# A change to a kernel

A Trainium2 kernel in Tile for eight cores. Each change is traced through the code before it is run; then its result is given, and at the end why.

## The inputs

From the reference program:

~~~python
D_MODEL = 1024
BATCH = 1
SEQ = 256
DEPTH = 2
D_CONV_A = 512
CONV_A_WIDTH = 3
D_CONV_B = 512
CONV_B_WIDTH = 31
N_HEADS = 16
HEAD_DIM = 64
D_ATTN = N_HEADS * HEAD_DIM
BLOCK_Q = 128
N_GROUPS = 4
EXPERTS_PER_GROUP = 8
N_EXPERTS = N_GROUPS * EXPERTS_PER_GROUP
TOP_K = 2
D_EXPERT = 512
ROW_CHUNK = 256
LN_EPS = 1e-5
DEEPNORM_ALPHA = (2 * DEPTH) ** 0.25
DEEPNORM_BETA = (8 * DEPTH) ** -0.25
N_EVEN = (DEPTH + 1) // 2
N_ODD = DEPTH // 2
D_IN_EVEN = 3 * D_CONV_A + 2 * D_CONV_B
D_MIX_EVEN = D_CONV_A + D_CONV_B
kernel_name = "hybrid_conv_stickbreak_hmoe_deepnorm"
~~~

The reference program's inputs, by name, type and shape, before any split over the cores:

~~~text
x: bfloat16 [1, 256, 1024]
even_w_in: bfloat16 [1, 1024, 2560]
even_conv_a: bfloat16 [1, 3, 512]
even_conv_b_w: bfloat16 [1, 31, 512]
even_conv_b_bias: bfloat16 [1, 512]
even_norm_b_g: bfloat16 [1, 512]
even_norm_b_b: bfloat16 [1, 512]
even_w_out: bfloat16 [1, 1024, 1024]
odd_w_qkv: bfloat16 [1, 1024, 3072]
odd_w_o: bfloat16 [1, 1024, 1024]
ln_mix_g: bfloat16 [2, 1024]
ln_mix_b: bfloat16 [2, 1024]
ln_ffn_g: bfloat16 [2, 1024]
ln_ffn_b: bfloat16 [2, 1024]
router_group_w: bfloat16 [2, 1024, 4]
router_group_b: bfloat16 [2, 4]
router_expert_w: bfloat16 [2, 1024, 32]
router_expert_b: bfloat16 [2, 32]
expert_w_up: bfloat16 [2, 32, 1024, 1024]
expert_w_down: bfloat16 [2, 32, 512, 1024]
~~~

## The kernel

This version passes the check below.

~~~python
import concourse.bass as bass
from concourse import mybir
AX = ("core_a", "core_b", "hbm")
BF = mybir.dt.bfloat16
F32 = mybir.dt.float32
U32 = mybir.dt.uint32
ALU = mybir.AluOpType
ACTF = mybir.ActivationFunctionType
ALPHA = 4.0 ** 0.25
EPS = 1e-5
C = 48
W = 256 - C
HOLD = {"rs1": 51, "ag1": 57, "w1": 81}
def input_shard_spec():
    return {
        "even_conv_a": (None, None, AX),
        "even_conv_b_w": (None, None, AX),
        "even_conv_b_bias": (None, AX),
        "even_norm_b_g": (None, AX),
        "even_norm_b_b": (None, AX),
        "odd_w_o": (None, AX, None),
        "expert_w_up": (None, AX, None, None),
        "expert_w_down": (None, AX, None, None),
    }
def kernel(tc, ins, outs):
    nc = tc.nc
    SYNC = mybir.DependencyInfo(mybir.DependencyClass.Sync, mybir.DependencyReason.DATA)
    G = [list(range(8))]
    V, S, P, T = nc.vector, nc.scalar, nc.gpsimd, nc.tensor
    import contextlib
    es = contextlib.ExitStack()
    with es:
        es.enter_context(tc.manual_schedule(engines={mybir.EngineType.Activation, mybir.EngineType.PE, mybir.EngineType.DVE, mybir.EngineType.SP}))
        cpool = es.enter_context(tc.sbuf_pool(name="cpool", bufs=1))
        wpool = es.enter_context(tc.sbuf_pool(name="wpool", bufs=12))
        xpool = es.enter_context(tc.sbuf_pool(name="xpool", bufs=2))
        psA = es.enter_context(tc.psum_pool(name="psA", bufs=4))
        psU = es.enter_context(tc.psum_pool(name="psU", bufs=2))
        psD = es.enter_context(tc.psum_pool(name="psD", bufs=2))
        def table(name):
            d = S.preload_act_table_set(name)
            tc.keep_in_program_order(d)
        def ct(shape, dt, name):
            return cpool.tile(shape, dt, name=name)
        def tmp(shape, dt, name):
            return xpool.tile(shape, dt, name=name, tag="t1k", bufs=6)
        def bank(kind, dt=F32):
            n = 512 if dt == F32 else 1024
            if kind == "A":
                return psA.tile([128, n], dt, name="bankA")
            if kind == "U":
                return psU.tile([128, n], dt, name="bankU")
            return psD.tile([128, n], dt, name="bankD")
        def warm(n, kind="D"):
            ps = bank(kind)
            for _ in range(n):
                T.matmul(ps[:], zer[:, 0:128], zer[:], start=True, stop=True)
        zer = ct([128, 512], BF, "zer")
        V.memset(zer[:], 0.0)
        identf = ct([128, 128], F32, "identf")
        P.memset(identf[:], 0.0)
        P.affine_select(out=identf[:], in_=identf[:], compare_op=ALU.not_equal, fill=1.0, base=0,
                        pattern=[[-1, 128]], channel_multiplier=1)
        identb = ct([128, 128], BF, "identb")
        V.tensor_copy(identb[:], identf[:])
        ones = ct([128, 128], BF, "ones")
        V.memset(ones[:], 1.0)
        umask = ct([128, 128], BF, "umask")
        P.affine_select(out=umask[:], in_=ones[:], compare_op=ALU.is_gt, fill=0.0, base=0,
                        pattern=[[1, 128]], channel_multiplier=-1)
        x = ins["x"][0]
        xb = cpool.tile([128, 2, 1024], BF, name="xb", tag="xb")
        prm = ct([37, 64], BF, "prm")
        nc.sync.dma_start(out=xb[:, 0, :], in_=x[0:128, :])
        nc.sync.dma_start(out=xb[:, 1, :], in_=x[128:256, :])
        nc.scalar.dma_start(out=prm[0:31, :], in_=ins["even_conv_b_w"][0])
        nc.scalar.dma_start(out=prm[31:34, :], in_=ins["even_conv_a"][0])
        nc.scalar.dma_start(out=prm[34:35, :], in_=ins["even_conv_b_bias"][:])
        nc.scalar.dma_start(out=prm[35:36, :], in_=ins["even_norm_b_g"][:])
        nc.scalar.dma_start(out=prm[36:37, :], in_=ins["even_norm_b_b"][:])
        table("silu_and_others")
        chunks = []
        def paced(out, in_, dist=4):
            d = nc.sync.dma_start(out=out, in_=in_)
            if len(chunks) >= dist:
                tc.add_manual_dep(d.ins, chunks[-dist].ins.name, SYNC, reason="pace")
            chunks.append(d)
        def hold(k, d):
            if k in HOLD:
                tc.add_manual_dep(chunks[HOLD[k]].ins, d.ins.name, SYNC, reason="hold")
        wup = {}
        wdn = {}
        def load_expert(l, e):
            src = ins["expert_w_up"][l, e].rearrange("(k p) n -> p k n", p=128)
            for hf in range(2):
                if (l, e, hf) == (0, 0, 0):
                    t = wfirst
                else:
                    t = wpool.tile([128, 4, 1024], BF, name="wch")
                for kk in range(4):
                    if (l, e, hf, kk) == (0, 0, 0, 0):
                        continue
                    paced(t[:, kk, :], src[:, 4 * hf + kk, :])
                wup[l, e, hf] = t
        def load_down(l, e):
            t = wpool.tile([128, 4, 1024], BF, name="wch")
            for kk in range(4):
                paced(t[:, kk, :], ins["expert_w_down"][l, e, 128 * kk:128 * kk + 128, :])
            wdn[l, e] = t
        def load_layer(l):
            for q in range(2):
                load_expert(l, 2 * q)
                load_expert(l, 2 * q + 1)
                load_down(l, 2 * q)
                load_down(l, 2 * q + 1)
        wfirst = wpool.tile([128, 4, 1024], BF, name="wch")
        paced(wfirst[:, 0, :], ins["expert_w_up"][0, 0, 0:128, :])
        pid = nc.sync.partition_id()
        pidv = nc.vector.partition_id()
        win = cpool.tile([128, 8, 7, 64], BF, name="win", tag="winq")
        win_src = ins["even_w_in"][0].rearrange("(k p) (s c) -> p k s c", p=128, c=512)
        for s, slot in ((4, 2), (3, 0), (1, 4), (2, 6), (0, 5)):
            nc.sync.dma_start(out=win[:, :, slot, :], in_=win_src[:, :, s, bass.ds(pid * 64, 64)])
        lnp = cpool.tile([4, 8, 256], BF, name="lnp", tag="lnp")
        for n, nm in enumerate(["ln_mix_g", "ln_mix_b", "ln_ffn_g", "ln_ffn_b"]):
            P.dma_start(out=lnp[:, 2 * n:2 * n + 2, :], in_=ins[nm].rearrange("l (j c) -> j l c", j=4))
        rgb = ct([8, 2, 128, 4], BF, "rgb")
        P.dma_start(out=rgb[:].rearrange("k l p n -> k l (p n)"), in_=ins["router_group_w"].rearrange("l (k p) n -> k l (p n)", p=128))
        reb = [wpool.tile([8, 128, 32], BF, name="wch") for l in range(2)]
        for l in range(2):
            P.dma_start(out=reb[l][:].rearrange("k p n -> k (p n)"), in_=ins["router_expert_w"][l].rearrange("(k p) n -> k (p n)", p=128))
        rbb = ct([1, 2, 36], BF, "rbb")
        P.dma_start(out=rbb[:, :, 0:4], in_=ins["router_group_b"][:, :].unsqueeze(0))
        P.dma_start(out=rbb[:, :, 4:36], in_=ins["router_expert_b"][:, :].unsqueeze(0))
        wout = ct([128, 1024], BF, "wout")
        wout_src = ins["even_w_out"][0].rearrange("(s r) n -> s r n", s=2)
        nc.sync.dma_start(out=wout[0:64, :], in_=wout_src[1, bass.ds(pid * 64, 64), :])
        nc.sync.dma_start(out=wout[64:128, :], in_=wout_src[0, bass.ds(pid * 64, 64), :])
        load_layer(0)
        wat = {}
        def load_attn():
            wqkv = cpool.tile([128, 8, 3, 128], BF, name="wqkv", tag="winq")
            wqkv_src = ins["odd_w_qkv"][0].rearrange("(k p) (s c) -> p k s c", p=128, c=1024)
            for s in range(3):
                paced(wqkv[:, :, s, :], wqkv_src[:, :, s, bass.ds(pid * 128, 128)])
            wo = ct([128, 1024], BF, "wo")
            paced(wo[:], ins["odd_w_o"][0])
            wat[0], wat[1] = wqkv, wo
        linc = ct([128, 128], BF, "linc")
        V.tensor_scalar(out=linc[:], in0=umask[:], scalar1=-1.0, scalar2=1.0, op0=ALU.mult, op1=ALU.add)
        mbig = ct([128, 128], BF, "mbig")
        V.tensor_scalar(out=mbig[:], in0=linc[:], scalar1=30000.0, scalar2=None, op0=ALU.mult)
        mneg = ct([128, 128], BF, "mneg")
        V.tensor_scalar(out=mneg[:], in0=linc[:], scalar1=-30000.0, scalar2=None, op0=ALU.mult)
        m16 = ct([128, 16], F32, "m16")
        V.tensor_reduce(out=m16[:], in_=identf[:].rearrange("p (r u) -> p u r", u=16), axis=mybir.AxisListType.X, op=ALU.add)
        sel = ct([128, 2, 32], BF, "sel")
        V.memset(sel[:], 0.0)
        for i in range(2):
            V.tensor_copy(sel[:, i, 16 * i:16 * i + 16], m16[:])
        m32 = ct([128, 32], F32, "m32")
        V.tensor_reduce(out=m32[:], in_=identf[:].rearrange("p (j t) -> p t j", t=32), axis=mybir.AxisListType.X, op=ALU.add)
        blk = ct([128, 1, 4, 32], F32, "blk")
        for n, sg in enumerate([1.0]):
            V.tensor_scalar(out=blk[:, n, :, :], in0=m32[:].unsqueeze(1).to_broadcast([128, 4, 32]),
                            scalar1=sg / 1024.0, scalar2=None, op0=ALU.mult)
        ej = ct([4, 4, 32], BF, "ej")
        V.tensor_copy(ej[:], identf[0:4, 0:4].unsqueeze(2).to_broadcast([4, 4, 32]))
        iotaC = ct([128, C], F32, "iotaC")
        P.iota(iotaC[:], pattern=[[1, C]], base=-1000, channel_multiplier=0, allow_small_or_imprecise_dtypes=True)
        iota32 = ct([32, 32], F32, "iota32")
        P.iota(iota32[:], pattern=[[1, 32]], base=0, channel_multiplier=0, allow_small_or_imprecise_dtypes=True)
        onef = ct([1, 32], F32, "onef")
        V.memset(onef[:], 1.0)
        mhalf = ct([128, 2], F32, "mhalf")
        V.memset(mhalf[:], -0.5)
        r_st = ct([128, 8, 4], F32, "r_st")
        r_rs = [[ct([128, 2, 512], BF, "r_rs%d%d" % (n, hf)) for hf in range(2)] for n in range(2)] * 2
        r_ag = [ct([128, 8, 256], BF, "r_ag%d" % n) for n in range(2)] * 2
        r_w = [ct([128, 2, 4], F32, "r_w%d" % n) for n in range(2)]
        allr = [r_st[:]] + [t[:] for t in r_rs[0] + r_rs[1] + r_ag[:2] + r_w]
        with tc.collective(replica_groups=G, shared_outs=allr, sems=16) as cc:
            nsem = [0]
            def xchg(dst, src, **kw):
                k = nsem[0]
                nsem[0] += 1
                inc = cc.remote_dma_broadcast_einops(dst, src, remote_sem=cc.sems[k], **kw)
                cc.wait_inc(cc.sems[k], inc, acquire=[dst])
            def rs(n, send, hf):
                xchg(r_rs[n][hf][:].rearrange("p i d -> p (i d)"), send[:].rearrange("p i d -> p (i d)"),
                     rearrange="R (S u) f -> S (R u) f", sizes={"u": 16})
            def ag(n, src):
                xchg(r_ag[n][:], src[:], repeat="R (q u) c -> S (R u) q c", sizes={"q": 8, "u": 16})
            def agt(xn):
                ps = bank("U", BF)
                for h in range(2):
                    T.transpose(ps[:, 128 * h:128 * h + 128], xn[:, 128 * h:128 * h + 128], identb[:])
                xnT = ct([128, 256], BF, "xnT")
                hold("ag1", V.tensor_copy(xnT[:], ps[:, 0:256]))
                xchg(r_ag[1][:], xnT[:], repeat="R p f -> S p R f")
            def sum_partials(n):
                ps = bank("U")
                for j in range(4):
                    for i in range(2):
                        T.matmul(ps[32 * j:32 * j + 32, 0:256], sel[:, i, :], r_rs[n][j // 2][:, i, 256 * (j % 2):256 * (j % 2) + 256],
                                 start=(i == 0), stop=(i == 1), tile_position=(0, 32 * j))
                return ps
            def deepnorm(ps, resid, gi, tag, last=False, l=None, w1=2):
                z = tmp([128, 256], F32, "z" + tag)
                st = ct([128, 2], F32, "st" + tag)
                V.scalar_tensor_tensor(out=z[:], in0=resid[:], scalar=ALPHA, in1=ps[:, 0:256], op0=ALU.mult, op1=ALU.add,
                                       accum_out=st[:, 0:1])
                junk = tmp([128, 256], F32, "jk" + tag)
                S.activation(out=junk[:], in_=z[:], func=ACTF.Square, accum_out=st[:, 1:2])
                if l is not None:
                    tp = bank("U")
                    for h in range(2):
                        T.transpose(tp[:, 128 * h:128 * h + 128], z[:, 128 * h:128 * h + 128], identf[:])
                    zt = tmp([128, 2, 128], F32, "zt" + tag)
                    S.copy(zt[:].rearrange("p h t -> p (h t)"), tp[:, 0:256])
                if l is None:
                    warm(w1)
                pst = bank("U")
                T.matmul(pst[:, 0:2], blk[:, 0].rearrange("p j t -> p (j t)"), st[:], start=True, stop=True)
                ms = ct([128, 2], F32, "ms" + tag)
                V.tensor_copy(ms[:], pst[:, 0:2])
                var = ct([128, 1], F32, "var" + tag)
                V.scalar_tensor_tensor(out=var[:], in0=ms[:, 0:1], scalar=ms[:, 0:1], in1=ms[:, 1:2], op0=ALU.mult, op1=ALU.subtract)
                lv = ct([128, 1], F32, "lv" + tag)
                S.activation(out=lv[:], in_=var[:], func=ACTF.Ln, bias=EPS, scale=-1.0)
                rstd = ct([128, 1], F32, "rstd" + tag)
                S.activation(out=rstd[:], in_=lv[:], func=ACTF.Exp, scale=-0.5)
                t1 = tmp([128, 256], F32, "t1" + tag)
                V.scalar_tensor_tensor(out=t1[:], in0=z[:], scalar=ms[:, 0:1], in1=lnv[:, gi], op0=ALU.subtract, op1=ALU.mult)
                xn = ct([128, 256], BF, "xn" + tag)
                V.scalar_tensor_tensor(out=xn[:], in0=t1[:], scalar=rstd[:], in1=lnv[:, gi + 2], op0=ALU.mult, op1=ALU.add)
                if l is not None:
                    lp = bank("U")
                    for h in range(2):
                        for j in range(4):
                            T.matmul(lp[0:32, 0:36], zt[:, h, 32 * j:32 * j + 32], rws[:, 2 * j + h, l, :],
                                     start=(h == 0 and j == 0), stop=(h == 1 and j == 3))
                    router(l, lp, ms, rstd, xn)
                xf = None
                if not last:
                    xf = ct([128, 256], F32, "xf" + tag)
                    V.scalar_tensor_tensor(out=xf[:], in0=t1[:], scalar=rstd[:], in1=lnv[:, gi + 2], op0=ALU.mult, op1=ALU.add)
                return xn, xf
            def router(l, lp, ms, rstd, xn):
                tg = "r%d" % l
                ag(2 * l, xn)
                lt = ct([32, 36], F32, "lt" + tg)
                V.scalar_tensor_tensor(out=lt[:], in0=sW[:, l, :], scalar=ms[0:32, 0:1], in1=lp[0:32, 0:36], op0=ALU.mult, op1=ALU.add)
                lg = ct([32, 36], F32, "lg" + tg)
                V.scalar_tensor_tensor(out=lg[:], in0=lt[:], scalar=rstd[0:32], in1=cW[:, l, :], op0=ALU.mult, op1=ALU.add)
                gm = ct([32, 1], F32, "gm" + tg)
                V.tensor_reduce(out=gm[:], in_=lg[:, 0:4], axis=mybir.AxisListType.X, op=ALU.max)
                pen = ct([32, 4], F32, "pen" + tg)
                V.tensor_scalar(out=pen[:], in0=lg[:, 0:4], scalar1=gm[:], scalar2=-1e30, op0=ALU.is_lt, op1=ALU.mult)
                em = ct([32, 4, 8], F32, "em" + tg)
                V.tensor_tensor(out=em[:], in0=lg[:, 4:36].rearrange("p (g e) -> p g e", g=4),
                                in1=pen[:].unsqueeze(2).to_broadcast([32, 4, 8]), op=ALU.add)
                gs = ct([32, 4], F32, "gs" + tg)
                V.tensor_scalar(out=gs[:], in0=lg[:, 0:4], scalar1=gm[:], scalar2=None, op0=ALU.subtract)
                ge = ct([32, 4], F32, "ge" + tg)
                gsum = ct([32, 1], F32, "gsum" + tg)
                S.activation(out=ge[:], in_=gs[:], func=ACTF.Exp, accum_out=gsum[:])
                emf = em[:].rearrange("p g e -> p (g e)")
                e8 = ct([32, 8], F32, "e8" + tg)
                V.max(out=e8[:], in_=emf)
                es_ = ct([32, 32], F32, "es" + tg)
                V.tensor_scalar(out=es_[:], in0=emf, scalar1=e8[:, 0:1], scalar2=None, op0=ALU.subtract)
                pe = ct([32, 32], F32, "pe" + tg)
                S.activation(out=pe[:], in_=es_[:], func=ACTF.Exp)
                table("silu_and_others")
                ws = ct([32, 32], F32, "ws" + tg)
                s2 = ct([32, 1], F32, "s2" + tg)
                V.scalar_tensor_tensor(out=ws[:], in0=emf, scalar=e8[:, 1:2], in1=pe[:], op0=ALU.is_ge, op1=ALU.mult, accum_out=s2[:])
                den = ct([32, 1], F32, "den" + tg)
                V.tensor_tensor(out=den[:], in0=s2[:], in1=gsum[:], op=ALU.mult)
                rec = ct([32, 1], F32, "rec" + tg)
                V.reciprocal(out=rec[:], in_=den[:])
                wg = ct([32, 32], F32, "wg" + tg)
                hold("w%d" % l, V.tensor_scalar(out=wg[:], in0=ws[:], scalar1=rec[:], scalar2=None, op0=ALU.mult))
                xchg(r_w[l][:], wg[:], rearrange="R (i u) (S e) -> S (R u) i e", sizes={"u": 16, "e": 4, "i": 2, "S": 8})
                if l == 0:
                    prep0(1)
                    prep2(2)
                    prep2(3)
                    prep3(1, P)
                    prep4(1)
                else:
                    warm(8)
            def evac(dst, src, k):
                if k % 2 == 0:
                    return V.tensor_copy(dst, src)
                return S.copy(dst, src)
            def overflow(l, xa, posm, wlf, acc):
                W2 = W // 2
                buf = cpool.tile([128, 3584], BF, name="ovbuf", tag="winq")
                y2 = cpool.tile([128, 2, 512], BF, name="ovy", tag="xb")
                xg2 = buf[:, 0:8 * W].rearrange("p (k c) -> p k c", k=8)
                h2 = buf[:, 8 * W:12 * W].rearrange("p (f c) -> p f c", f=4)
                sm2 = buf[:, 12 * W:14 * W].rearrange("p (i c) -> p i c", i=2)
                sw2 = buf[:, 14 * W:16 * W].rearrange("p (i c) -> p i c", i=2)
                io = tmp([128, 256], F32, "ovio")
                P.iota(io[:], pattern=[[1, 256]], base=C - 1000, channel_multiplier=0, allow_small_or_imprecise_dtypes=True)
                ds = bass.ds
                with tc.For_i(0, 4) as e:
                    for i in range(2):
                        V.tensor_scalar(out=sm2[:, i], in0=io[:, 0:W], scalar1=posm[:, ds(e + 4 * i, 1)], scalar2=None, op0=ALU.is_equal)
                        V.tensor_scalar(out=sw2[:, i], in0=sm2[:, i], scalar1=wlf[:, ds(e + 4 * i, 1)], scalar2=None, op0=ALU.mult)
                    with tc.For_i(0, 4) as j:
                        ps = bank("D")
                        for kk in range(2):
                            for i in range(2):
                                T.matmul(ps[:, 256 * kk:256 * kk + W], xa[:, ds(2 * j + i, 1), 128 * kk:128 * kk + 128].rearrange("p o c -> p (o c)"),
                                         sm2[:, i], start=(i == 0), stop=(i == 1))
                        V.tensor_copy(xg2[:, ds(2 * j, 2), :], ps[:].rearrange("p (k c) -> p k c", k=2)[:, :, 0:W])
                    with tc.For_i(0, 4) as m:
                        wst = cpool.tile([128, 8, 2, 128], BF, name="ovw", tag="lnp")
                        for g in range(2):
                            P.dma_start(out=wst[:, :, g, :], in_=ins["expert_w_up"][l, ds(e, 1), :, ds(512 * g + 128 * m, 128)].rearrange("o (k p) n -> p (o k) n", p=128))
                        ps = bank("U")
                        for g in range(2):
                            for k in range(8):
                                T.matmul(ps[:, 256 * g:256 * g + W], wst[:, k, g, :], xg2[:, k], start=(k == 0), stop=(k == 7))
                        sg = tmp([128, 256], F32, "ovsg")
                        S.activation(out=sg[:, 0:W], in_=ps[:, 0:W], func=ACTF.Silu)
                        V.tensor_tensor(out=h2[:, ds(m, 1), :].rearrange("p o c -> p (o c)"), in0=sg[:, 0:W], in1=ps[:, 256:256 + W], op=ALU.mult)
                    st2 = tmp([128, 2, 2, 128], BF, "ovst")
                    pt = bank("U", BF)
                    for s in range(2):
                        for i in range(2):
                            T.transpose(pt[0:W2, 256 * s + 128 * i:256 * s + 128 * i + 128], sw2[:, i, W2 * s:W2 * s + W2], identb[:])
                    V.tensor_copy(st2[0:W2].rearrange("p s i t -> p (s i t)"), pt[0:W2, 0:512])
                    for n in range(2):
                        wst = cpool.tile([128, 4, 512], BF, name="ovw", tag="lnp")
                        P.dma_start(out=wst[:], in_=ins["expert_w_down"][l, ds(e, 1), :, 512 * n:512 * n + 512].rearrange("o (f p) n -> p (o f) n", p=128))
                        for s in range(2):
                            ps = bank("D")
                            for f in range(4):
                                T.matmul(ps[0:W2, :], h2[:, f, W2 * s:W2 * s + W2], wst[:, f, :], start=(f == 0), stop=(f == 3))
                            V.tensor_copy(y2[0:W2, s, :], ps[0:W2, :])
                        for i in range(2):
                            for s in range(2):
                                T.matmul(acc[i][n][:], st2[0:W2, s, i, :], y2[0:W2, s, :], start=False, stop=True, skip_group_check=True)
            def moe(l, xa):
                tg = "m%d" % l
                wl = r_w[l]
                wlf = wl[:].rearrange("p i e -> p (i e)")
                mask = ct([128, 8], BF, "mask" + tg)
                V.tensor_scalar(out=mask[:], in0=wlf, scalar1=0.0, scalar2=None, op0=ALU.is_gt)
                pp = bank("U")
                T.matmul(pp[:, 0:8], umask[:], mask[:], start=True, stop=True, skip_group_check=True)
                T.matmul(pp[:, 4:8], ones[:], mask[:, 0:4], start=False, stop=True, skip_group_check=True)
                for i in range(2):
                    T.matmul(pp[:, 8:12], ones[:], mask[:, 4 * i:4 * i + 4], start=False, stop=(i == 1), skip_group_check=True)
                posm = ct([128, 8], F32, "posm" + tg)
                V.scalar_tensor_tensor(out=posm[:], in0=mask[:], scalar=-1000.0, in1=pp[:, 0:8], op0=ALU.mult, op1=ALU.add)
                sm = xpool.tile([128, 8, C], BF, name="sm", bufs=1)
                sw = xpool.tile([128, 8, C], BF, name="sw", bufs=1)
                smv = sm[:].rearrange("p (i q b) c -> p q i b c", i=2, q=2)
                posv = posm[:].rearrange("p (i q b) -> p q i b", i=2, q=2)
                for q in range(2):
                    for i in range(2):
                        V.tensor_tensor(out=smv[:, q, i], in0=iotaC[:].unsqueeze(1).to_broadcast([128, 2, C]),
                                        in1=posv[:, q, i].unsqueeze(2).to_broadcast([128, 2, C]), op=ALU.is_equal)
                cnti = ct([1, 1], mybir.dt.int32, "cnti" + tg)
                V.tensor_reduce(out=cnti[:], in_=pp[0:1, 8:12], axis=mybir.AxisListType.X, op=ALU.max)
                P.tensor_tensor(out=sw[:], in0=sm[:], in1=wlf.unsqueeze(2).to_broadcast([128, 8, C]), op=ALU.mult)
                xg = []
                for q in range(2):
                    t = xpool.tile([128, 8, 2 * C], BF, name="xg")
                    for hf in range(2):
                        ps = bank("A")
                        for kk in range(4):
                            k = 4 * hf + kk
                            j, h = k // 2, k % 2
                            for i in range(2):
                                T.matmul(ps[:, 2 * C * kk:2 * C * kk + 2 * C], xa[:, 2 * j + i, 128 * h:128 * h + 128],
                                         sm[:, 4 * i + 2 * q:4 * i + 2 * q + 2, :].rearrange("p e c -> p (e c)"),
                                         start=(i == 0), stop=(i == 1))
                        evac(t[:, 4 * hf:4 * hf + 4, :].rearrange("p k c -> p (k c)"), ps[:, 0:8 * C], hf)
                    xg.append(t)
                swt = []
                def selt(q):
                    ps = bank("U", BF)
                    for i in range(2):
                        T.transpose(ps[0:2 * C, 128 * i:128 * i + 128],
                                    sw[:, 4 * i + 2 * q:4 * i + 2 * q + 2, :].rearrange("p e c -> p (e c)"), identb[:])
                    t = xpool.tile([2 * C, 2, 128], BF, name="swt")
                    V.tensor_copy(t[:].rearrange("p i t -> p (i t)"), ps[0:2 * C, 0:256])
                    swt.append(t)
                hs = {}
                ups = {}
                def up(e, hf):
                    q, b = e // 2, e % 2
                    if hf == 0:
                        ups[e] = bank("U")
                    ps = ups[e]
                    w = wup[l, e, hf]
                    for m in range(8):
                        for kk in range(4):
                            T.matmul(ps[:, C * m:C * m + C], w[:, kk, 128 * m:128 * m + 128],
                                     xg[q][:, 4 * hf + kk, C * b:C * b + C], start=(hf == 0 and m == 0 and kk == 0),
                                     stop=(hf == 1 and kk == 3), skip_group_check=True)
                    if hf == 1:
                        sg = xpool.tile([128, 4 * C], F32, name="sg")
                        S.activation(out=sg[:], in_=ps[:, 0:4 * C], func=ACTF.Silu)
                        h = xpool.tile([128, 4, C], BF, name="h", bufs=3)
                        V.tensor_tensor(out=h[:].rearrange("p f c -> p (f c)"), in0=sg[:], in1=ps[:, 4 * C:8 * C], op=ALU.mult)
                        hs[e] = h
                dn = {}
                def down(e):
                    q, b = e // 2, e % 2
                    if b == 0:
                        dn[q] = [bank("D"), bank("D")]
                    w = wdn[l, e]
                    for fk in range(4):
                        for dk in range(8):
                            ps = dn[q][dk // 4]
                            o = 2 * C * (dk % 4) + C * b
                            T.matmul(ps[:, o:o + C], w[:, fk, 128 * dk:128 * dk + 128], hs[e][:, fk, :],
                                     start=(b == 0 and fk == 0 and dk % 4 == 0), stop=(fk == 3), skip_group_check=True)
                        if e == 3 and fk < 3:
                            warm(1, "U")
                def ytev(q):
                    t = xpool.tile([128, 8, 2 * C], BF, name="yt")
                    for hf in range(2):
                        evac(t[:, 4 * hf:4 * hf + 4, :].rearrange("p k c -> p (k c)"), dn[q][hf][:, 0:8 * C], hf)
                    return t
                def ytr(t, kind):
                    y = xpool.tile([2 * C, 2, 512], BF, name="y")
                    for n in range(2):
                        ps = bank(kind, BF)
                        for dk in range(4):
                            T.transpose(ps[0:2 * C, 128 * dk:128 * dk + 128], t[:, 4 * n + dk, :], identb[:])
                        evac(y[:, n, :], ps[0:2 * C, 0:512], n)
                    return y
                acc = []
                def comb(q, y, n):
                    for i in range(2):
                        T.matmul(acc[i][n][:], swt[q][:, i, :], y[:, n, :], start=(q == 0), stop=(q == 1))
                up(0, 0)
                up(0, 1)
                selt(0)
                selt(1)
                up(1, 0)
                up(1, 1)
                down(0)
                up(2, 0)
                up(2, 1)
                down(1)
                yt0 = ytev(0)
                up(3, 0)
                y0 = ytr(yt0, "D")
                up(3, 1)
                acc += [[bank("A") for n in range(2)] for i in range(2)]
                down(2)
                down(3)
                yt1 = ytev(1)
                comb(0, y0, 0)
                y1 = ytr(yt1, "U")
                comb(0, y0, 1)
                for n in range(2):
                    comb(1, y1, n)
                rv = nc.values_load(cnti[0:1, 0:1], engines=[mybir.EngineType.PE, mybir.EngineType.Activation, mybir.EngineType.DVE, mybir.EngineType.Pool, mybir.EngineType.SP])
                with tc.If(rv > C, preferred_fallthrough_block=False):
                    overflow(l, xa, posm, wlf, acc)
                if l == 0:
                    load_attn()
                    load_layer(1)
                for n in range(2):
                    send = xpool.tile([128, 2, 512], BF, name="send")
                    for i in range(2):
                        d = evac(send[:, i, :], acc[i][n][:], i)
                    rs(2 * l + 1, send, n)
                if l == 0:
                    hold("rs1", d)
            warm(7)
            xT = cpool.tile([128, 8, 256], BF, name="xT", tag="xT")
            for g in range(4):
                ps = bank("A", BF)
                for kk in range(2):
                    k = 2 * g + kk
                    for a in range(2):
                        T.transpose(ps[:, 256 * kk + 128 * a:256 * kk + 128 * a + 128], xb[:, a, 128 * k:128 * k + 128], identb[:])
                evac(xT[:, 2 * g:2 * g + 2, :].rearrange("p k t -> p (k t)"), ps[:, 0:512], g)
                if g % 2 == 0:
                    V.tensor_copy(win[:, :, 3 - g, :], win[:, :, 2 - g, :])
            prm_ps = bank("A")
            prmd = ct([37, 2, 64], BF, "prmd")
            V.tensor_copy(prmd[:], prm[:].unsqueeze(1).to_broadcast([37, 2, 64]))
            T.matmul(prm_ps[:, 0:37], prmd[:].rearrange("p s c -> p (s c)"), identb[0:37, 0:37], start=True, stop=True)
            prmT = ct([128, 38], F32, "prmT")
            V.memset(prmT[:], 0.0)
            V.tensor_copy(prmT[:, 0:37], prm_ps[:, 0:37])
            halfw = ct([128, 31], F32, "halfw")
            V.tensor_scalar(out=halfw[:], in0=prmT[:, 0:31], scalar1=0.5, scalar2=None, op0=ALU.mult)
            dg = ct([128, 16, 64], BF, "dg")
            V.memset(dg[64:128, 15, :], 0.0)
            V.tensor_tensor(out=dg[0:64], in0=identb[0:64, 0:64].unsqueeze(1).to_broadcast([64, 16, 64]),
                            in1=halfw[0:64, 0:31:2].unsqueeze(2).to_broadcast([64, 16, 64]), op=ALU.mult)
            V.tensor_tensor(out=dg[64:128, 0:15], in0=identb[64:128, 64:128].unsqueeze(1).to_broadcast([64, 15, 64]),
                            in1=halfw[64:128, 1:31:2].unsqueeze(2).to_broadcast([64, 15, 64]), op=ALU.mult)
            dga = ct([64, 3, 64], BF, "dga")
            V.tensor_tensor(out=dga[:], in0=identb[0:64, 0:64].unsqueeze(1).to_broadcast([64, 3, 64]),
                            in1=prmT[0:64, 31:34].unsqueeze(2).to_broadcast([64, 3, 64]), op=ALU.mult)
            selb = ct([37, 128], BF, "selb")
            V.tensor_copy(selb[:], identb[0:37, 34:35].to_broadcast([37, 128]))
            pv = bank("A")
            pa = bank("A")
            for s, col in ((2, 256), (0, 0)):
                for k in range(8):
                    T.matmul(pv[:, col:col + 256], win[:, k, s:s + 2, :].rearrange("p s c -> p (s c)"), xT[:, k, :],
                             start=(k == 0), stop=(k == 7))
            for k in range(8):
                T.matmul(pa[0:64, 256:512], win[:, k, 6, :], xT[:, k, :], start=(k == 0), stop=(k == 7))
            for k in range(8):
                T.matmul(pa[:, 0:256], win[:, k, 4:6, :].rearrange("p s c -> p (s c)"), xT[:, k, :], start=(k == 0), stop=(k == 7))
            g2 = ct([128, 288], BF, "g2")
            V.memset(g2[:], 0.0)
            th = tmp([128, 256], F32, "th")
            S.activation(out=th[:], in_=pv[:, 256:512], func=ACTF.Tanh, scale=0.5)
            V.scalar_tensor_tensor(out=g2[0:64, 30:286], in0=th[0:64], scalar=1.0, in1=pv[0:64, 0:256], op0=ALU.add, op1=ALU.mult)
            V.scalar_tensor_tensor(out=g2[64:128, 29:285], in0=th[64:128], scalar=1.0, in1=pv[64:128, 0:256], op0=ALU.add, op1=ALU.mult)
            p2 = ct([64, 258], BF, "p2")
            V.memset(p2[:, 0:2], 0.0)
            av = tmp([64, 256], F32, "av")
            S.copy(av[:], pa[0:64, 256:512])
            V.tensor_tensor(out=p2[:, 2:258], in0=av[:], in1=pa[0:64, 0:256], op=ALU.mult)
            ab = ct([128, 256], F32, "ab")
            S.copy(ab[64:128], pa[64:128, 0:256])
            pc = bank("A")
            for i in range(2):
                for kk in range(16):
                    T.matmul(pc[:, 64 * i:64 * i + 64], g2[:, 2 * kk + 128 * i:2 * kk + 128 * i + 128], dg[:, kk, :],
                             start=(kk == 0), stop=False)
                T.matmul(pc[:, 64 * i:64 * i + 64], selb[:], prm[:], start=False, stop=True)
            st0 = ct([128, 4], F32, "st0")
            V.tensor_reduce(out=st0[:, 0:2], in_=pc[:, 0:128].rearrange("p (i c) -> p i c", i=2), axis=mybir.AxisListType.X, op=ALU.add)
            sqj = tmp([128, 256], F32, "sqj")
            for i in range(2):
                S.activation(out=sqj[:, 64 * i:64 * i + 64], in_=pc[:, 64 * i:64 * i + 64], func=ACTF.Square, accum_out=st0[:, 2 + i:3 + i])
            gbt = ct([128, 2, 64], F32, "gbt")
            V.tensor_copy(gbt[:].rearrange("p i c -> p (i c)"), pc[:, 0:128])
            xchg(r_st[:], st0[:], repeat="R p c -> S p R c")
            pca = bank("A")
            for kk in range(3):
                T.matmul(pca[64:128, 0:256], dga[:, kk, :], p2[:, kk:kk + 256], start=(kk == 0), stop=(kk == 2),
                         tile_position=(0, 64))
            yT = ct([128, 256], BF, "yT")
            V.tensor_tensor(out=yT[64:128], in0=ab[64:128], in1=pca[64:128, 0:256], op=ALU.mult)
            lnv = ct([128, 8, 256], BF, "lnv")
            xres = ct([128, 256], F32, "xres0")
            own = ct([128, 2, 32], BF, "own")
            V.memset(own[:], 0.0)
            for i in range(2):
                V.tensor_copy(own[:, i, 16 * i:16 * i + 16], identb[:, bass.ds(pidv * 16, 16)])
            rwf = ct([128, 2, 8, 36], F32, "rwf")
            rbf = ct([1, 2, 36], F32, "rbf")
            P.tensor_copy(rbf[:], rbb[:])
            onesf = ct([128, 32], F32, "onesf")
            P.memset(onesf[:], 1.0)
            gcol = ct([128, 4, 4, 2], F32, "gcol")
            rws = ct([128, 8, 2, 36], F32, "rws")
            bbc = ct([128, 2, 8, 32], F32, "bbc")
            sW = ct([32, 2, 36], F32, "sW")
            cW = ct([32, 2, 36], F32, "cW")
            def prep0(l):
                ps = bank("D")
                for n in range(36):
                    src = rgb[:, l, :, n] if n < 4 else reb[l][:, :, n - 4]
                    T.matmul(ps[:, 8 * n:8 * n + 8], src, identb[0:8, 0:8], start=True, stop=True)
                S.copy(rwf[:, l], ps[:, 0:288].rearrange("p (n k) -> p k n", k=8))
            def prep1():
                ps = bank("D")
                for v in range(4):
                    for h in range(2):
                        T.matmul(ps[:, 8 * v + 4 * h:8 * v + 4 * h + 4], lnp[:, v, 128 * h:128 * h + 128], identb[0:4, 0:4],
                                 start=True, stop=True)
                S.copy(gcol[:].rearrange("p v j h -> p v h j"), ps[:, 0:32].rearrange("p (v h j) -> p v h j", v=4, h=2))
                ps = bank("D")
                for i in range(2):
                    for j in range(4):
                        T.matmul(ps[32 * j:32 * j + 32, 0:256], own[:, i, :], xb[:, i, 256 * j:256 * j + 256],
                                 start=(i == 0), stop=(i == 1), tile_position=(0, 32 * j))
                S.copy(xres[:], ps[:, 0:256])
            def prep2(n):
                ps = bank("D")
                T.matmul(ps[:], ej[:].rearrange("p j t -> p (j t)"),
                         lnp[:, 2 * n:2 * n + 2, :].rearrange("p a c -> p (a c)"), start=True, stop=True)
                S.copy(lnv[:, 2 * n:2 * n + 2, :].rearrange("p a c -> p (a c)"), ps[:])
            def prep3(l, eng):
                eng.tensor_tensor(out=rws[:, :, l, :], in0=rwf[:, l], in1=gcol[:, l].rearrange("p j h -> p (j h)").unsqueeze(2).to_broadcast([128, 8, 36]), op=ALU.mult)
                eng.tensor_copy(bbc[:, l], gcol[:, 2 + l].rearrange("p j h -> p (j h)").unsqueeze(2).to_broadcast([128, 8, 32]))
            def prep4(l):
                ps = bank("D")
                for k in range(8):
                    T.matmul(ps[0:32, 0:36], onesf[:], rws[:, k, l, :], start=(k == 0), stop=(k == 7))
                T.matmul(ps[0:32, 36:72], onef[:], rbf[:, l, :], start=True, stop=False)
                for k in range(8):
                    T.matmul(ps[0:32, 36:72], bbc[:, l, k, :], rwf[:, l, k, :], start=False, stop=(k == 7))
                S.activation(out=sW[:, l, :], in_=ps[0:32, 0:36], func=ACTF.Copy, scale=-1.0)
                S.copy(cW[:, l, :], ps[0:32, 36:72])
            prep0(0)
            prep1()
            prep2(0)
            prep2(1)
            tot = ct([128, 4], F32, "tot0")
            V.tensor_reduce(out=tot[:], in_=r_st[:].rearrange("p r c -> p c r"), axis=mybir.AxisListType.X, op=ALU.add)
            mb = ct([128, 4], F32, "mb")
            V.tensor_scalar(out=mb[:], in0=tot[:], scalar1=1.0 / 512.0, scalar2=None, op0=ALU.mult)
            msq = ct([128, 2], F32, "msq")
            V.tensor_tensor(out=msq[:], in0=mb[:, 0:2], in1=mb[:, 0:2], op=ALU.mult)
            vb = ct([128, 2], F32, "vb")
            V.scalar_tensor_tensor(out=vb[:], in0=mb[:, 2:4], scalar=EPS, in1=msq[:], op0=ALU.add, op1=ALU.subtract)
            rsb = ct([128, 2], F32, "rsb")
            P.tensor_tensor(out=rsb[:], in0=vb[:], in1=mhalf[:], op=ALU.pow)
            nb = ct([128, 2, 64], BF, "nb")
            for i in range(2):
                V.tensor_scalar(out=nb[:, i, :], in0=gbt[:, i, :], scalar1=mb[:, i:i + 1], scalar2=rsb[:, i:i + 1],
                                op0=ALU.subtract, op1=ALU.mult)
            pnb = bank("A", BF)
            for i in range(2):
                T.transpose(pnb[0:64, 128 * i:128 * i + 128], nb[:, i, :], identb[:])
            S.activation(out=yT[0:64], in_=pnb[0:64, 0:256], func=ACTF.Silu, scale=prmT[0:64, 35:36], bias=prmT[0:64, 36:37])
            def project(k, oT, w):
                for n in range(2):
                    send = xpool.tile([128, 2, 512], BF, name="send")
                    for i in range(2):
                        ps = bank("A")
                        T.matmul(ps[:], oT[:, 128 * i:128 * i + 128], w[:, 512 * n:512 * n + 512], start=True, stop=True)
                        d = evac(send[:, i, :], ps[:], i)
                    rs(k, send, n)
                hold("rs%d" % k, d)
            prep3(0, V)
            project(0, yT, wout)
            table("natural_log_exp_and_others")
            prep4(0)
            xn, xf = deepnorm(sum_partials(0), xres, 0, "a", l=0)
            moe(0, r_ag[0])
            warm(8)
            table("natural_log_exp_and_others")
            xn, xf2 = deepnorm(sum_partials(1), xf, 4, "b")
            agt(xn)
            wqkv, wo = wat[0], wat[1]
            warm(10)
            xT2 = r_ag[1][:].rearrange("p r (h j i u) -> p h j i r u", h=2, j=4, i=2)
            pq = bank("A")
            for k in range(8):
                T.matmul(pq[:, 0:256], wqkv[:, k, 0, :], xT2[:, k % 2, k // 2], start=(k == 0), stop=(k == 7))
            pk = bank("A")
            for k in range(8):
                T.matmul(pk[:, 0:256], wqkv[:, k, 1, :], xT2[:, k % 2, k // 2], start=(k == 0), stop=(k == 7))
            qT = ct([128, 256], BF, "qT")
            S.activation(out=qT[:], in_=pq[:, 0:256], func=ACTF.Copy, scale=0.125)
            kT = ct([128, 256], BF, "kT")
            V.tensor_copy(kT[:], pk[:, 0:256])
            kN = ct([128, 256], BF, "kN")
            V.tensor_scalar(out=kN[:], in0=kT[:], scalar1=-1.0, scalar2=None, op0=ALU.mult)
            po = bank("U")
            zs, sps, prs = [], [], []
            for h in range(2):
                r = slice(64 * h, 64 * h + 64)
                pz = bank("A")
                T.matmul(pz[:, 0:256], kT[r, 0:128], qT[r, :], start=True, stop=True, skip_group_check=True)
                T.matmul(pz[:, 256:384], kT[r, 128:256], qT[r, 128:256], start=False, stop=True, skip_group_check=True)
                T.matmul(pz[:, 0:128], identb[:], mneg[:], start=False, stop=True, skip_group_check=True)
                T.matmul(pz[:, 256:384], identb[:], mneg[:], start=False, stop=True, skip_group_check=True)
                zs.append(pz)
            pvv = bank("D")
            for k in range(8):
                T.matmul(pvv[:, 0:256], wqkv[:, k, 2, :], xT2[:, k % 2, k // 2], start=(k == 0), stop=(k == 7))
            vT = ct([128, 256], BF, "vT")
            V.tensor_copy(vT[:], pvv[:, 0:256])
            vt = ct([128, 2, 128], BF, "vt")
            for h in range(2):
                r = slice(64 * h, 64 * h + 64)
                pr = bank("A")
                T.matmul(pr[:, 0:256], kN[r, 0:128], qT[r, :], start=True, stop=True, skip_group_check=True)
                T.matmul(pr[:, 256:384], kN[r, 128:256], qT[r, 128:256], start=False, stop=True, skip_group_check=True)
                T.matmul(pr[:, 0:128], identb[:], mbig[:], start=False, stop=True, skip_group_check=True)
                T.matmul(pr[:, 256:384], identb[:], mbig[:], start=False, stop=True, skip_group_check=True)
                prs.append(pr)
            warm(3)
            pvt = bank("U", BF)
            for a in range(2):
                T.transpose(pvt[:, 128 * a:128 * a + 128], vT[:, 128 * a:128 * a + 128], identb[:])
            azs, sps, ats = [], [], []
            for h in range(2):
                az = xpool.tile([128, 384], F32, name="az")
                S.activation(out=az[:], in_=zs[h][:, 0:384], func=ACTF.Abs)
                azs.append(az)
            for h in range(2):
                S.activation(out=azs[h][:], in_=azs[h][:], func=ACTF.Exp, scale=-1.0)
            for h in range(2):
                S.activation(out=azs[h][:], in_=azs[h][:], func=ACTF.Ln, bias=1.0)
                sp = xpool.tile([128, 384], BF, name="sp")
                V.scalar_tensor_tensor(out=sp[:], in0=zs[h][:, 0:384], scalar=0.0, in1=azs[h][:], op0=ALU.max, op1=ALU.add)
                sps.append(sp)
            V.tensor_copy(vt[:].rearrange("p a d -> p (a d)"), pvt[:, 0:256])
            for h in range(2):
                sp = sps[h]
                pr = prs[h]
                T.matmul(pr[:, 0:256], linc[:], sp[:, 0:256], start=False, stop=True, skip_group_check=True)
                T.matmul(pr[:, 128:256], ones[:], sp[:, 256:384], start=False, stop=True, skip_group_check=True)
                T.matmul(pr[:, 256:384], linc[:], sp[:, 256:384], start=False, stop=True, skip_group_check=True)
                at = xpool.tile([128, 384], BF, name="at")
                S.activation(out=at[:], in_=pr[:, 0:384], func=ACTF.Exp, scale=-1.0)
                ats.append(at)
                warm(1)
            for h in range(2):
                r = slice(64 * h, 64 * h + 64)
                at = ats[h]
                T.matmul(po[r, 0:256], vt[:, 0, r], at[:, 0:256], start=True, stop=True, tile_position=(0, 64 * h), skip_group_check=True)
                T.matmul(po[r, 128:256], vt[:, 1, r], at[:, 256:384], start=False, stop=True, tile_position=(0, 64 * h), skip_group_check=True)
            oT = ct([128, 256], BF, "oT")
            V.tensor_copy(oT[:], po[:, 0:256])
            project(2, oT, wo)
            warm(8)
            xn, xf3 = deepnorm(sum_partials(2), xf2, 1, "c", l=1)
            moe(1, r_ag[2])
            warm(5)
            table("natural_log_exp_and_others")
            xn, _ = deepnorm(sum_partials(3), xf3, 5, "d", last=True)
            fin = r_ag[3][:].rearrange("p (j i) c -> p j i c", i=2)
            ov = outs[0][0].rearrange("(i p) (j c) -> p j i c", i=2, j=4)
            for hf in range(2):
                xchg(r_ag[3][:, 4 * hf:4 * hf + 4, :], xn[64 * hf:64 * hf + 64, :], repeat="R (q u) c -> S (R u) q c", sizes={"q": 4, "u": 16})
                for i in range(2):
                    (nc.sync if i == 0 else nc.scalar).dma_start(out=ov[:, 2 * hf:2 * hf + 2, i], in_=fin[:, 2 * hf:2 * hf + 2, i])
~~~

## The check

Each version is built for the chip and then run in the instruction-level simulator with its race detector on. The run must end, and the outputs must be finite and agree with the reference within bounds. A version can fail by a data race, a semaphore race, a deadlock, NaN or inf, wrong values, a read of memory that it has not written, or a refusal by the build. The simulator fills memory that was never written with NaN and refuses most reads of bytes that still belong to an earlier tile. Tile gives a tile its slot at its first write; tiles of one tag take their slots in the order in which the code first writes them, while other ready work may be reordered; a deadlock over slots is found when the kernel is built. The race detector takes semaphore waits and drains, with what follows from them, as order. Queue order serves between TensorE's matmuls and transposes, except in the row-tile case below; on another engine it does not order a compute instruction's write after an earlier compute instruction's read, whatever the distance. It also counts as data races, when nothing orders them, two engines on one PSUM bank and 32-partition quadrant, reads included; two matmuls from different row tiles of one tiling mode into one bank and quadrant; and two Pool instructions in which different Q7 cores both read or both write the same 16 partitions, the cores being counted from each operand's start partition. A wait on an engine's compute instruction covers its earlier compute instructions. Most reads of SBUF or PSUM bytes last written under another tensor's name are refused, padding included.

## Change 1, to the kernel above

~~~diff
--- before.py
+++ after.py
@@ -297,34 +297,34 @@
                 return S.copy(dst, src)
             def overflow(l, xa, posm, wlf, acc):
                 W2 = W // 2
-                buf = cpool.tile([128, 3584], BF, name="ovbuf", tag="winq")
-                y2 = cpool.tile([128, 2, 512], BF, name="ovy", tag="xb")
-                xg2 = buf[:, 0:8 * W].rearrange("p (k c) -> p k c", k=8)
-                h2 = buf[:, 8 * W:12 * W].rearrange("p (f c) -> p f c", f=4)
-                sm2 = buf[:, 12 * W:14 * W].rearrange("p (i c) -> p i c", i=2)
-                sw2 = buf[:, 14 * W:16 * W].rearrange("p (i c) -> p i c", i=2)
+                ds = bass.ds
+                xg2 = cpool.tile([128, 8, W], BF, name="ovx", tag="xT")
+                buf = cpool.tile([128, 8, W], BF, name="ovb", tag="xb")
+                y2 = cpool.tile([128, 2, 512], BF, name="ovy", tag="dg")
+                h2, sm2, sw2 = buf[:, 0:4], buf[:, 4:6], buf[:, 6:8]
                 io = tmp([128, 256], F32, "ovio")
                 P.iota(io[:], pattern=[[1, 256]], base=C - 1000, channel_multiplier=0, allow_small_or_imprecise_dtypes=True)
-                ds = bass.ds
                 with tc.For_i(0, 4) as e:
                     for i in range(2):
                         V.tensor_scalar(out=sm2[:, i], in0=io[:, 0:W], scalar1=posm[:, ds(e + 4 * i, 1)], scalar2=None, op0=ALU.is_equal)
                         V.tensor_scalar(out=sw2[:, i], in0=sm2[:, i], scalar1=wlf[:, ds(e + 4 * i, 1)], scalar2=None, op0=ALU.mult)
-                    with tc.For_i(0, 4) as j:
-                        ps = bank("D")
-                        for kk in range(2):
+                    for h in range(2):
+                        with tc.For_i(0, 4) as j:
+                            ps = bank("U")
                             for i in range(2):
-                                T.matmul(ps[:, 256 * kk:256 * kk + W], xa[:, ds(2 * j + i, 1), 128 * kk:128 * kk + 128].rearrange("p o c -> p (o c)"),
+                                T.matmul(ps[:, 0:W], xa[:, ds(2 * j + i, 1), 128 * h:128 * h + 128].rearrange("p o c -> p (o c)"),
                                          sm2[:, i], start=(i == 0), stop=(i == 1))
-                        V.tensor_copy(xg2[:, ds(2 * j, 2), :], ps[:].rearrange("p (k c) -> p k c", k=2)[:, :, 0:W])
+                            V.tensor_copy(xg2[:, ds(2 * j + h, 1), :].rearrange("p o c -> p (o c)"), ps[:, 0:W])
                     with tc.For_i(0, 4) as m:
                         wst = cpool.tile([128, 8, 2, 128], BF, name="ovw", tag="lnp")
                         for g in range(2):
                             P.dma_start(out=wst[:, :, g, :], in_=ins["expert_w_up"][l, ds(e, 1), :, ds(512 * g + 128 * m, 128)].rearrange("o (k p) n -> p (o k) n", p=128))
                         ps = bank("U")
-                        for g in range(2):
-                            for k in range(8):
-                                T.matmul(ps[:, 256 * g:256 * g + W], wst[:, k, g, :], xg2[:, k], start=(k == 0), stop=(k == 7))
+                        T.matmul(ps[:], zer[:, 0:128], zer[:], start=True, stop=False, skip_group_check=True)
+                        with tc.For_i(0, 8) as k:
+                            for g in range(2):
+                                T.matmul(ps[:, 256 * g:256 * g + W], wst[:, ds(k, 1), g, :].rearrange("p o c -> p (o c)"),
+                                         xg2[:, ds(k, 1), :].rearrange("p o c -> p (o c)"), start=False, stop=True, skip_group_check=True)
                         sg = tmp([128, 256], F32, "ovsg")
                         S.activation(out=sg[:, 0:W], in_=ps[:, 0:W], func=ACTF.Silu)
                         V.tensor_tensor(out=h2[:, ds(m, 1), :].rearrange("p o c -> p (o c)"), in0=sg[:, 0:W], in1=ps[:, 256:256 + W], op=ALU.mult)
@@ -337,14 +337,14 @@
                     for n in range(2):
                         wst = cpool.tile([128, 4, 512], BF, name="ovw", tag="lnp")
                         P.dma_start(out=wst[:], in_=ins["expert_w_down"][l, ds(e, 1), :, 512 * n:512 * n + 512].rearrange("o (f p) n -> p (o f) n", p=128))
-                        for s in range(2):
-                            ps = bank("D")
+                        with tc.For_i(0, 2) as s:
+                            ps = bank("U")
                             for f in range(4):
-                                T.matmul(ps[0:W2, :], h2[:, f, W2 * s:W2 * s + W2], wst[:, f, :], start=(f == 0), stop=(f == 3))
-                            V.tensor_copy(y2[0:W2, s, :], ps[0:W2, :])
+                                T.matmul(ps[0:W2, :], h2[:, f, ds(W2 * s, W2)], wst[:, f, :], start=(f == 0), stop=(f == 3))
+                            V.tensor_copy(y2[0:W2, ds(s, 1), :].rearrange("p o c -> p (o c)"), ps[0:W2, :])
                         for i in range(2):
                             for s in range(2):
-                                T.matmul(acc[i][n][:], st2[0:W2, s, i, :], y2[0:W2, s, :], start=False, stop=True, skip_group_check=True)
+                                T.matmul(acc[i][n][:], st2[0:W2, s, i, :], y2[0:W2, s, :], start=False, stop=False, skip_group_check=True)
             def moe(l, xa):
                 tg = "m%d" % l
                 wl = r_w[l]
@@ -441,7 +441,7 @@
                 acc = []
                 def comb(q, y, n):
                     for i in range(2):
-                        T.matmul(acc[i][n][:], swt[q][:, i, :], y[:, n, :], start=(q == 0), stop=(q == 1))
+                        T.matmul(acc[i][n][:], swt[q][:, i, :], y[:, n, :], start=(q == 0), stop=(q == 1), skip_group_check=True)
                 up(0, 0)
                 up(0, 1)
                 selt(0)
@@ -458,20 +458,19 @@
                 up(3, 1)
                 acc += [[bank("A") for n in range(2)] for i in range(2)]
                 down(2)
-                down(3)
-                yt1 = ytev(1)
                 comb(0, y0, 0)
-                y1 = ytr(yt1, "U")
                 comb(0, y0, 1)
-                for n in range(2):
-                    comb(1, y1, n)
                 rv = nc.values_load(cnti[0:1, 0:1], engines=[mybir.EngineType.PE, mybir.EngineType.Activation, mybir.EngineType.DVE, mybir.EngineType.Pool, mybir.EngineType.SP])
                 with tc.If(rv > C, preferred_fallthrough_block=False):
                     overflow(l, xa, posm, wlf, acc)
                 if l == 0:
                     load_attn()
                     load_layer(1)
+                down(3)
+                yt1 = ytev(1)
+                y1 = ytr(yt1, "U")
                 for n in range(2):
+                    comb(1, y1, n)
                     send = xpool.tile([128, 2, 512], BF, name="send")
                     for i in range(2):
                         d = evac(send[:, i, :], acc[i][n][:], i)
@@ -498,7 +497,7 @@
             V.tensor_copy(prmT[:, 0:37], prm_ps[:, 0:37])
             halfw = ct([128, 31], F32, "halfw")
             V.tensor_scalar(out=halfw[:], in0=prmT[:, 0:31], scalar1=0.5, scalar2=None, op0=ALU.mult)
-            dg = ct([128, 16, 64], BF, "dg")
+            dg = cpool.tile([128, 16, 64], BF, name="dg", tag="dg")
             V.memset(dg[64:128, 15, :], 0.0)
             V.tensor_tensor(out=dg[0:64], in0=identb[0:64, 0:64].unsqueeze(1).to_broadcast([64, 16, 64]),
                             in1=halfw[0:64, 0:31:2].unsqueeze(2).to_broadcast([64, 16, 64]), op=ALU.mult)
~~~

### Trace

1. The diff, hunk by hunk.
   - `overflow` buffers: `xg2` moves to tag "xT", `buf` (now `h2`, `sm2`, `sw2`) to "xb", `y2` to "dg"; "winq" is no longer used there.
   - Gather: the `j` loop is run once per `h`, in bank "U" instead of "D", columns 0:W.
   - Up: one zeroing matmul, then `For_i(0, 8) as k` with `start=False`.
   - Down: `For_i(0, 2) as s`, bank "U", register offsets in `h2` and `y2`.
   - Overflow's `acc` matmuls get `stop=False`; `comb` gets `skip_group_check=True`.
   - `moe`: both `comb(0, ...)`, the `If` and the layer-1 loads now come before `down(3)`, `ytev(1)`, `ytr` and `comb(1, ...)`.
   - `dg` gets an explicit tag.

2. Sizes. W = 256 - 48 = 208 and W2 = 104. `xg2` takes 8*208*2 = 3328 B against `xT`'s 8*256*2 = 4096 B. `buf` takes 3328 B against `xb`'s 4096 B. `y2` takes 2*512*2 = 2048 B against `dg`'s 16*64*2 = 2048 B. "winq" stays at `win`'s 7168 B. No tag grows.

3. Are the old owners finished? `xT` is last read by the `pa` matmuls. `dg` is last read by the `pc` matmuls. `xb` is last read in `prep1`. All three come before the first `moe`, and none is used again. The second `moe` takes the slots from the first overflow's tiles. "lnp" is as before: its last reads, `prep2(2)` and `prep2(3)`, sit in the router ahead of `moe(0)`.

4. Gather indices. For h=0 the trips j=0, 1, 3 write rows 0, 2, 6; for h=1 they write 1, 3, 7, so all eight rows are filled under the name `ovx`. Row k=2j+h comes from `xa[:, ds(2 * j + i, 1), 128 * h:...]`, the pairing `j, h = k // 2, k % 2` of the main path. The copy reads `ps[:, 0:W]`, exactly what the two matmuls wrote.

5. Up loop. Does `start=False` on all 16 matmuls meet stale bits or data? `T.matmul(ps[:], zer[:, 0:128], zer[:], start=True, ...)` covers 128 partitions and 512 columns. The Trainium skill's PSUM page says such a write clears the bank's bits, overwrites and sets them on its columns. Trip k=0 then adds onto zero for g=0 (columns 0:208) and g=1 (256:464); k=4 and k=7 add further. One group cannot clear the other's bits, since nothing later in the bank starts. The Silu reads 0:208 and the product 256:464. `wst[:, ds(k, 1), g, :]` is [128, 128] and `xg2[:, ds(k, 1), :]` is [128, 208]: contraction 128, legal.

6. Down loop. s=0 reads `h2` columns 0:104, s=1 reads 104:208, the last legal element. `m` = 0..3 filled all four `h2` rows. The output is [104, 512] in one bank. `y2[0:W2, ds(s, 1), :]` is written for both s before the combining matmuls, which read only partitions 0:104. There is no read of unwritten or foreign bytes.
   `h2`, `sm2` and `sw2` are disjoint rows 0:4, 4:6 and 6:8 of one tile; their orders are Tile's to make. The deepest nest is `e`, `m`, `k`; register counts are not shown, and nothing printed shows them exceeded.

7. Banks across the `If`. Now `dn[1]` is half accumulated: `down(2)` has run and `down(3)` has not. Both "D" slots belong to it, since the pool has two. A `bank("D")` inside the overflow would wait for a release that lies after the `If`. Every D request there has become "U": gather, up, `pt` and down all use "U". Of the earlier U tiles, `pp` ends with `posm` and `cnti`, the `selt` banks with their copies, and `ups[3]` with its Silu and product, all issued before the `If`. The two U slots can therefore turn over. Inside, `ps` ends with its evacuation each trip, and `pt` after the `st2` copy.

8. Does `down(3)` still add correctly? `down(2)` starts at fk=0 on dk=0 and dk=4, clearing each whole bank, and fills columns 96*(dk%4) + 0:48. `down(3)` uses +48:96, whose bits are still clear, so fk=0 overwrites and fk=1..3 add. No other tile holds those banks meanwhile, and the interposed `warm(1, "U")` goes to other banks.

9. `acc`. `comb(0, y0, n)` starts the four A banks, and four is the pool's size. Overflow asks for no A bank. It adds with `start=False`; later `comb(1, y1, n)` adds with `start=False, stop=True`. If the branch is skipped, the sum is comb(0)+comb(1), as before. The early `stop=False` has no effect on the hardware by the same skill page. Evacuation of n=0 while PE runs `comb(1, y1, 1)` touches `acc[i][0]` against `acc[i][1]`, different banks.

10. Can the earlier loads deadlock? Layer 0 makes chunks 0..47 and `load_attn` makes 48..51, so HOLD 51 is `wo`, and it waits on the last evacuation `d`. Layer 1's chunks follow it on SP. Its twelve "wch" tiles need slots up to that of `wdn[0, 3]`, released by `down(3)`. Does anything before `d` need SP past chunk 50? `down(3)` reads `wdn[0, 3]` from chunks 44..47, before the hold. `ytev`, `ytr` and `comb` need PE, DVE, ACT and PSUM only. For their slot the `wqkv` chunks need only `win`'s release. So PE reaches `d` without SP, and SP then resumes. Waiting on a reader later in the code is already present on this tag: `dn2` and `dn3` are tiles 13 and 14 of 12 slots and wait on slots such as that of `reb`, whose layer-1 half is read only in `prep0(1)`.

11. Other tiles held over the `If`: `hs[3]` (h has 3 buffers), `swt` for both q (2 buffers) and `y0`, already consumed. `yt1` and `y1` take the second of two. `send` is written after `comb(1, y1, n)` for its own n. All fit. `rv` comes from `cnti`, written at the start of `moe`.

12. Weighing. No fault was met. The riskiest new access is the open accumulation of `dn[1]` across the branch; it is closed by `ps = bank("U")` in the overflow. Second is the layer-1 load issued ahead of `down(3)`, closed by the fact that nothing `d` needs lies on SP behind chunk 51. What remains is unseen builder behaviour on deeper nested loops. The forecast is a pass.

Verdict before the run: it passes the check (chance of passing: 81 in 100).

### Result

The version passed the check.

## Why change 1 passed

A near version deadlocked:

~~~text
concourse.bass_interp.DeadlockException: Deadlock detected!
Tile bankD_1205 (needed by I-1171, BassTileConditionalBlock from kernel.py::464) is waiting for a slot of tag 'bankD' (without tag= or offset=, a tile's tag is its name) of pool 'psD' (bufs=2); all of that tag's slots are held by bankD_1126, bankD_1127.
If the tiles on a line above must be live at the same time, raise bufs= for their tag or give some of them another tag.
Core 0, ins I-1315, InstDMACopy from kernel.py::84 deadlocked waiting for instruction I-1171, BassTileConditionalBlock from kernel.py::464 to start in instruction I-1315
[cut]
~~~

From that version to this one:

~~~diff
--- before.py
+++ after.py
@@ -311,5 +311,5 @@
                     for h in range(2):
                         with tc.For_i(0, 4) as j:
-                            ps = bank("D")
+                            ps = bank("U")
                             for i in range(2):
                                 T.matmul(ps[:, 0:W], xa[:, ds(2 * j + i, 1), 128 * h:128 * h + 128].rearrange("p o c -> p (o c)"),
~~~

The `If` now stands between `down(2)` and `down(3)`. `down(2)` executed `dn[q] = [bank("D"), bank("D")]`, and `psD` has `bufs=2`. Both banks stay live until `ytev(1)` evacuates them after the `If`, so any "D" tile inside `overflow` would wait for a release that lies behind the block needing it. Here all four bank requests in `overflow` are "U" (gather, up, `pt`, down), and each earlier U tile has its last reader before the `If`.

The near version differs in one line: the gather's `ps = bank("D")`. Its message says bankD_1205, needed by the BassTileConditionalBlock I-1171, waits while bankD_1126 and bankD_1127 hold all slots. The message does not name the variable, but the code leaves only `dn[1]`: no other "D" tile taken before the `If` has an access after it. I-1315, an InstDMACopy, waits for the block, likely a paced load on SP, which is among the engines of `values_load`.

The first kernel also used "D" in `overflow`, safely, because `down(3)` and `yt1 = ytev(1)` came before the `If`. The deciding rule, that a slot is freed only after the holder's last access, is shown by the message and the pool's `bufs=2`. The near version gives no program, so nothing of it reaches a chip.

The trace in hindsight. Step 7 decided it: it found both "D" slots held by `dn[1]` across the branch, and the near run shows that very deadlock. Recounted and sound are chunks 0..47 and 48..51, the twelve layer-1 "wch" tiles, the byte sizes, and the `down` column offsets. No step that the verdict rests on is false, but two details slip. Step 11 lists `swt` for both q as held over the `If`, though `swt[0]` is last read by `comb(0, y0, 1)` before it. Step 10 says that PE reaches `d`, though `d` is the `S.copy` that `evac` makes for i=1. The build settles step 12's doubt about nested loops and step 10's about SP ordering. The printed result does not say whether any core took the overflow arm, so the arithmetic of steps 4 to 6 rests on the code.

To carry over. When a conditional block is moved into the middle of an accumulation, list the PSUM tiles live across it and check that the block asks for no slot of a tag those tiles fill completely.
